# A change to a kernel

A Trainium2 kernel in Tile for eight cores. Each change is traced through the code before it is run; then its result is given, and at the end why.

## The inputs

From the reference program:

~~~python
D_MODEL = 2048
BATCH = 1
SEQ = 256
DEPTH = 1
N_MIXERS = 2
N_A = (DEPTH + N_MIXERS - 1) // N_MIXERS
N_B = DEPTH // N_MIXERS
HEAD_DIM = 64
N_MAPS = D_MODEL // HEAD_DIM
DA_HEADS = N_MAPS // 2
DA_VDIM = 2 * HEAD_DIM
SW_Q_HEADS = N_MAPS
SW_KV_HEADS = 4
SW_WINDOW = 128
BLOCK = 128
NUM_BUCKETS = 32
MAX_DISTANCE = 128
D_FF = 5632
CONV_WIDTH = 3
EPS = 1e-6
kernel_name = "hybrid_diffattn_swa_sink_convffn"
_drawn_inputs = setup_float32
def setup_float32(seed: int = 0) -> dict:
    key = jax.random.key(0)
    ks = jax.random.split(key, 23)
    def nrm(k, shape, scale):
        return jax.random.normal(k, shape, jnp.float32) * scale
    da_w = 2 * DA_HEADS * 2 * HEAD_DIM + DA_HEADS * DA_VDIM
    sw_w = (SW_Q_HEADS + 2 * SW_KV_HEADS) * HEAD_DIM
    return {
        "x": nrm(ks[0], (BATCH, SEQ, D_MODEL), 1.0),
        "rel_table": nrm(ks[1], (NUM_BUCKETS, N_MAPS), 0.5),
        "attn_norm_g": 1.0 + nrm(ks[2], (DEPTH, D_MODEL), 0.02),
        "ffn_norm_g": 1.0 + nrm(ks[3], (DEPTH, D_MODEL), 0.02),
        "da_w_qkv": nrm(ks[4], (N_A, D_MODEL, da_w), D_MODEL ** -0.5),
        "da_w_o": nrm(ks[5], (N_A, DA_HEADS * DA_VDIM, D_MODEL), (DA_HEADS * DA_VDIM) ** -0.5),
        "da_q_gain": 1.0 + nrm(ks[6], (N_A, HEAD_DIM), 0.02),
        "da_k_gain": 1.0 + nrm(ks[7], (N_A, HEAD_DIM), 0.02),
        "da_lam_q1": nrm(ks[8], (N_A, HEAD_DIM), 0.1),
        "da_lam_k1": nrm(ks[9], (N_A, HEAD_DIM), 0.1),
        "da_lam_q2": nrm(ks[10], (N_A, HEAD_DIM), 0.1),
        "da_lam_k2": nrm(ks[11], (N_A, HEAD_DIM), 0.1),
        "da_sub_gain": 1.0 + nrm(ks[12], (N_A, DA_VDIM), 0.02),
        "sw_w_qkv": nrm(ks[13], (N_B, D_MODEL, sw_w), D_MODEL ** -0.5),
        "sw_w_o": nrm(ks[14], (N_B, SW_Q_HEADS * HEAD_DIM, D_MODEL), (SW_Q_HEADS * HEAD_DIM) ** -0.5),
        "sw_q_gain": 1.0 + nrm(ks[15], (N_B, HEAD_DIM), 0.02),
        "sw_k_gain": 1.0 + nrm(ks[16], (N_B, HEAD_DIM), 0.02),
        "sw_sinks": nrm(ks[17], (N_B, SW_Q_HEADS), 1.0),
        "ffn_w_in": nrm(ks[18], (DEPTH, D_MODEL, 2 * D_FF), D_MODEL ** -0.5),
        "ffn_conv_w": nrm(ks[19], (DEPTH, CONV_WIDTH, 2 * D_FF), CONV_WIDTH ** -0.5),
        "ffn_conv_b": nrm(ks[20], (DEPTH, 2 * D_FF), 0.02),
        "ffn_w_out": nrm(ks[21], (DEPTH, D_FF, D_MODEL), D_FF ** -0.5),
    }
def setup_float32(seed=0):
    import zlib
    import numpy as np
    out = dict(_drawn_inputs(seed))
    spreads = {}
    factors = {'ffn_norm_g': 4.816,
     'da_q_gain': 3.904,
     'da_k_gain': 4.201,
     'da_lam_k1': 8.0,
     'da_lam_q2': 8.0,
     'da_sub_gain': 4.448,
     'ffn_conv_b': 4.697}
    for name, (base, spread) in spreads.items():
        noise = np.random.default_rng([zlib.crc32(name.encode()), seed]).standard_normal(out[name].shape)
        drawn = base * np.exp(spread * noise) if base else spread * noise
        out[name] = __import__('jax').numpy.asarray(drawn.astype(out[name].dtype))
    for name, factor in factors.items():
        out[name] = (out[name] * factor).astype(out[name].dtype)
    return out
def setup_inputs():
    return {k: jnp.asarray(v).astype(jnp.bfloat16) for k, v in setup_float32(0).items()}
~~~

## The kernel

This version passes the check below.

~~~python
import numpy as np
import ml_dtypes
import concourse.bass as bass
import concourse.tile as tile
from concourse import mybir
BF = mybir.dt.bfloat16
F32 = mybir.dt.float32
F16 = mybir.dt.float16
ACTF = mybir.ActivationFunctionType
ALU = mybir.AluOpType
AX = mybir.AxisListType
EPS = 1e-6
LAM_INIT = 0.2
GROUPS = [list(range(8))]
OUTSTANDING = 5
def input_shard_spec():
    ax = ("core_a", "core_b", "hbm")
    return {
        "rel_table": (None, ax),
        "ffn_norm_g": (None, ax),
        "da_w_o": (None, None, ax),
        "ffn_w_out": (None, None, ax),
    }
def _onehot_rev():
    d = 255 - np.arange(256)
    df = np.maximum(d, 1).astype(np.float32)
    large = 16 + (np.log(df / np.float32(16)) / np.float32(np.log(8.0)) * np.float32(16)).astype(np.int32)
    b = np.where(d < 16, d, np.minimum(large, 31))
    oh = np.zeros((32, 256), np.float32)
    oh[b, np.arange(256)] = 1.0
    return oh.astype(ml_dtypes.bfloat16)
def kernel(tc, ins, outs):
    nc = tc.nc
    out = outs[0]
    x = ins["x"]
    wqkv = ins["da_w_qkv"]
    w_in = ins["ffn_w_in"]
    act = nc.scalar.activation
    mm = nc.tensor.matmul
    SYNC = mybir.DependencyInfo(mybir.DependencyClass.Sync, mybir.DependencyReason.DATA)
    from contextlib import ExitStack
    with ExitStack() as es:
        sb = es.enter_context(tc.sbuf_pool(name="sb", bufs=1))
        wk2 = es.enter_context(tc.sbuf_pool(name="wk2", bufs=3))
        wp = es.enter_context(tc.sbuf_pool(name="wp", bufs=3))
        psz = es.enter_context(tc.psum_pool(name="psz", bufs=1))
        ps = es.enter_context(tc.psum_pool(name="ps", bufs=7))
        def bank(shape, dtype, name):
            return ps.tile(shape, dtype, name=name, tag="m")
        o_all = [[sb.tile([128, 8, 128], BF, name=f"o_all{t}{h}") for h in range(2)] for t in range(2)]
        h_all = [[sb.tile([128, 8, 128], BF, name=f"h_all{t}{cb}") for cb in range(2)] for t in range(2)]
        ssq_all = [sb.tile([8, 128], F32, name=f"ssq_all{t}") for t in range(2)]
        a_all = [[sb.tile([128, 8, 128], BF, name=f"a_all{j}_{t}") for t in range(2)] for j in range(5)]
        a_half = [sb.tile([128, 4, 128], BF, name=f"a_half_{t}") for t in range(2)]
        FIN = ((0, 0, 256), (1, 0, 192), (1, 192, 256))
        fin = [sb.tile([128, 8, 256], BF, name=f"fin{t}") for t in range(2)]
        landing = [fin[t][:, :, c0:c1] for t, c0, c1 in FIN]
        shared = [*o_all[0], *o_all[1], *h_all[0], *h_all[1], *ssq_all, *[b for a in a_all for b in a], *a_half]
        cc = es.enter_context(
            tc.collective(replica_groups=GROUPS, sems=len(shared) + len(FIN), shared_outs=[t[:] for t in shared] + [t[:] for t in fin])
        )
        sem_of = {id(t): s for t, s in zip(shared, cc.sems)}
        def gather_ap(s, dst, src, pattern="R p f -> S p R f", **kw):
            inc = cc.remote_dma_broadcast_einops(dst, src, remote_sem=s, repeat=pattern, **kw)
            cc.wait_inc(s, inc, acquire=[dst])
        def gather(dst, src, *args, **kw):
            gather_ap(sem_of[id(dst)], dst[:], src, *args, **kw)
        es.enter_context(tc.manual_schedule(engines={mybir.EngineType.PE, mybir.EngineType.SP, mybir.EngineType.Activation, mybir.EngineType.DVE}))
        ones = sb.tile([128, 256], BF, name="ones")
        nc.vector.memset(ones[:], 1.0)
        ident = sb.tile([128, 128], BF, name="ident")
        nc.gpsimd.memset(ident[:], 0.0)
        nc.gpsimd.affine_select(out=ident[:], in_=ident[:], compare_op=ALU.not_equal, fill=1.0, base=0, pattern=[[-1, 128]], channel_multiplier=1)
        anti = sb.tile([128, 128], BF, name="anti")
        nc.gpsimd.memset(anti[:], 0.0)
        nc.gpsimd.affine_select(out=anti[:], in_=anti[:], compare_op=ALU.not_equal, fill=1.0, base=-127, pattern=[[1, 128]], channel_multiplier=1)
        rows1 = sb.tile([32, 128], BF, name="rows1")
        nc.vector.memset(rows1[:], 0.0)
        zt = psz.tile([128, 512], F32, name="zt", tag="z")
        def warm(n, cols=256):
            for _ in range(n):
                mm(zt[:, 0:cols], lhsT=ones[:, 0:128], rhs=ones[:, 0:cols], start=True, stop=True)
        nc.scalar.dma_start(out=rows1[0:16, :], in_=ins["attn_norm_g"][0, :].rearrange("(k p) -> k p", p=128))
        stream = []
        gate = []
        def load(dst, src):
            d = nc.sync.dma_start(out=dst, in_=src)
            if len(stream) >= OUTSTANDING:
                tc.add_manual_dep(d.ins, stream[-OUTSTANDING].ins.name, SYNC, reason="pace the weight stream")
            for g in gate:
                tc.add_manual_dep(d.ins, g.ins.name, SYNC, reason="leave the DMA engines to the exchange")
            stream.append(d)
        x_sb = [sb.tile([128, 2048], BF, name=f"x{t}") for t in range(2)]
        wq_sb, wk_sb, wv_sb = [wp.tile([128, 16, 256], BF, name=n, tag="w") for n in ("wq", "wk", "wv")]
        def load_x(t, hf):
            load(x_sb[t][:, hf * 1024:(hf + 1) * 1024], x[0, t * 128:(t + 1) * 128, hf * 1024:(hf + 1) * 1024])
        load_x(0, 0)
        stream.append(nc.scalar.dma_start(out=x_sb[0][:, 1024:], in_=x[0, 0:128, 1024:]))
        rel_sb = sb.tile([32, 4], BF, name="rel_sb")
        nc.scalar.dma_start(out=rel_sb[:], in_=ins["rel_table"][:, :])
        oh_d = nc.inline_tensor(_onehot_rev(), name="onehot_rev")
        oh = sb.tile([32, 256], BF, name="oh")
        nc.scalar.dma_start(out=oh[:], in_=oh_d[:, :])
        nc.scalar.preload_act_table_set("natural_log_exp_and_others")
        pid = nc.sync.partition_id()
        def load_w(w_sb, base, cs=range(4)):
            for c in cs:
                load(
                    w_sb[:, c * 4:(c + 1) * 4, :],
                    wqkv[0, c * 512:(c + 1) * 512, bass.ds(pid * 256 + base, 256)].rearrange("(k p) n -> p k n", p=128),
                )
        gr_d = nc.dram_tensor("gr_scratch", [4, 384], BF)
        gr_sb = sb.tile([4, 384], BF, name="gr_sb")
        btoe = sb.tile([128, 4, 256], BF, name="btoe")
        xs = sb.tile([128, 2, 256], BF, name="xs")
        winH = sb.tile([128, 16, 128], BF, name="winH")
        wo_sb = sb.tile([128, 16, 256], BF, name="wo")
        wo_v = ins["da_w_o"][0].rearrange("(k p) n -> p k n", p=128)
        winA = sb.tile([128, 16, 512], BF, name="winA")
        winB = sb.tile([128, 16, 896], BF, name="winB")
        w_in_v = w_in[0].rearrange("(k p) n -> p k n", p=128)
        wout_t = [wp.tile([128, 16, 256], BF, name=f"wout{j}", tag="w") for j in range(3)]
        wout_sb = [wout_t[j // 2][:, (j % 2) * 8:(j % 2) * 8 + 8, :] for j in range(5)]
        wouth_sb = wout_t[2][:, 8:12, :]
        w_out_v = ins["ffn_w_out"][0].rearrange("(r c) n -> c r n", c=704)
        def weights():
            for c in range(4):
                yield wo_sb[:, c * 4:(c + 1) * 4, :], wo_v[:, c * 4:(c + 1) * 4, :]
            for w_sb, off, n, width in ((winA, 0, 4, 256), (winB, 256, 2, 448)):
                for k in range(0, 16, n):
                    for g in range(2):
                        yield w_sb[:, k:k + n, g * width:(g + 1) * width], w_in_v[:, k:k + n, bass.ds(pid * 704 + g * 5632 + off, width)]
            for j in range(5):
                for q in range(2):
                    yield wout_sb[j][:, q * 4:(q + 1) * 4], w_out_v[j * 128:(j + 1) * 128, q * 4:(q + 1) * 4]
                    if j < 4:
                        r = j * 2 + q
                        yield wouth_sb[r * 16:(r + 1) * 16], ins["ffn_w_out"][0, r * 704 + 640:(r + 1) * 704].rearrange("(a p) n -> p a n", a=4)
        rest = weights()
        def load_next(n):
            for _, (dst, src) in zip(range(n), rest):
                load(dst, src)
        load_w(wq_sb, 0)
        rows1b = sb.tile([32, 128], BF, name="rows1b")
        nc.gpsimd.memset(rows1b[:], 0.0)
        for k, nm in ((0, "da_q_gain"), (1, "da_k_gain")):
            nc.gpsimd.dma_start(out=rows1b[k:k + 1, :].rearrange("o (t d) -> o t d", t=2), in_=ins[nm][0:1, :].unsqueeze(1).broadcast_to([1, 2, 64]))
        nc.gpsimd.dma_start(out=rows1b[2:3, :], in_=ins["da_sub_gain"][0:1, :])
        nc.gpsimd.dma_start(out=rows1b[3:5, :], in_=ins["ffn_norm_g"][0, :].rearrange("(k p) -> k p", p=128))
        lam_in = sb.tile([1, 4, 64], BF, name="lam_in")
        for k, nm in enumerate(("da_lam_q1", "da_lam_k1", "da_lam_q2", "da_lam_k2")):
            nc.gpsimd.dma_start(out=lam_in[:, k, :], in_=ins[nm][0:1, :])
        gpid = nc.gpsimd.partition_id()
        rows2 = sb.tile([64, 128], BF, name="rows2")
        nc.vector.memset(rows2[:], 0.0)
        cw, cb_ = ins["ffn_conv_w"], ins["ffn_conv_b"]
        for g in range(2):
            for tap in range(3):
                nc.gpsimd.dma_start(out=rows2[g * 20 + tap * 5: g * 20 + tap * 5 + 5, :], in_=cw[0, tap, bass.ds(gpid * 704 + g * 5632, 640)].rearrange("(j c) -> j c", c=128))
            nc.gpsimd.dma_start(out=rows2[g * 20 + 15:g * 20 + 20, :], in_=cb_[0, bass.ds(gpid * 704 + g * 5632, 640)].rearrange("(j c) -> j c", c=128))
            nc.gpsimd.dma_start(out=rows2[40:43, g * 64:(g + 1) * 64], in_=cw[0, :, bass.ds(gpid * 704 + g * 5632 + 640, 64)])
            nc.gpsimd.dma_start(out=rows2[43:44, g * 64:(g + 1) * 64], in_=cb_[0:1, bass.ds(gpid * 704 + g * 5632 + 640, 64)])
        bones = sb.tile([128, 128], BF, name="bones")
        nc.vector.memset(bones[:], 0.0)
        nc.vector.memset(bones[0:64, 0:64], 1.0 / 64)
        nc.vector.memset(bones[64:128, 64:128], 1.0 / 64)
        ones_f = sb.tile([8, 128], F32, name="ones_f")
        nc.vector.memset(ones_f[:], 1.0 / 2048)
        eps_t = sb.tile([128, 2], F32, name="eps_t")
        nc.vector.memset(eps_t[:, 0:1], EPS)
        nc.vector.memset(eps_t[:, 1:2], EPS * EPS)
        ones_v = sb.tile([128, 128], BF, name="ones_v")
        nc.vector.memset(ones_v[:], 1.0 / 128)
        nc.vector.memset(gr_sb[:], -1e30)
        ones_1 = sb.tile([1, 128], F32, name="ones_1")
        nc.vector.memset(ones_1[:], 1.0)
        conv_in = [sb.tile([128, 258], BF, name=f"conv_in{i}") for i in range(11)]
        for t_ in conv_in:
            nc.vector.memset(t_[:, 0:2], 0.0)
        cols1 = sb.tile([128, 32], F32, name="cols1")
        xT = [sb.tile([128, 16, 128], BF, name=f"xT{t}") for t in range(2)]
        scr = sb.tile([128, 1024], BF, name="scr")
        ssq4 = sb.tile([128, 2, 2], F32, name="ssq4")
        msx = sb.tile([128, 2], F32, name="msx")
        rx = sb.tile([128, 2], F32, name="rx")
        emx = sb.tile([128, 2, 128], BF, name="emx")
        def x_tr(t, c):
            pt = bank([128, 4, 128], BF, "pt")
            for k in range(4):
                nc.tensor.transpose(pt[:, k, :], x_sb[t][:, (c * 4 + k) * 128:(c * 4 + k + 1) * 128], ident[:])
            return pt
        def x_ev(t, c, pt, on_act):
            if on_act:
                for k in range(4):
                    act(xT[t][:, c * 4 + k, :], pt[:, k, :], ACTF.Copy, scale=cols1[:, c * 4 + k:c * 4 + k + 1])
            else:
                nc.vector.tensor_tensor(xT[t][:, c * 4:(c + 1) * 4, :], pt[:], cols1[:, c * 4:(c + 1) * 4].unsqueeze(2).broadcast_to([128, 4, 128]), ALU.mult)
        def x_squares(t, hfs=(0, 1)):
            for hf in hfs:
                act(scr[:], x_sb[t][:, hf * 1024:(hf + 1) * 1024], ACTF.Square, accum_out=ssq4[:, hf, t:t + 1])
        scr2 = sb.tile([128, 1024], BF, name="scr2")
        def x_squares_dve(t, hf):
            xs_ = x_sb[t][:, hf * 1024:(hf + 1) * 1024]
            nc.vector.tensor_tensor_reduce(scr2[:], xs_, xs_, 1.0, 0.0, ALU.mult, ALU.add, ssq4[:, hf, t:t + 1])
        def x_stats(t):
            c = slice(t, t + 1)
            nc.vector.tensor_scalar(msx[:, c], ssq4[:, 0, c], ssq4[:, 1, c], 1.0 / 2048, ALU.add, ALU.mult)
            nc.vector.tensor_scalar(emx[:, t, :], ones[:, 0:128], msx[:, c], EPS, ALU.mult, ALU.mult)
        def rsqrt(dst, src, eps=EPS):
            act(dst, src, ACTF.Ln, bias=eps_t[:, 0:1] if eps == EPS else eps_t[:, 1:2])
            act(dst, dst, ACTF.Exp, scale=-0.5)
        def proj(dst, w_sb, t, kts):
            for kt in kts:
                for h in range(2):
                    mm(dst[:, h, :], lhsT=w_sb[:, kt, h * 128:(h + 1) * 128], rhs=xT[t][:, kt, :], start=kt == 0 and h == 0, stop=kt == 15 and h == 1)
        pvv = [None, None]
        def proj_v(t, kts):
            for kt in kts:
                mm(pvv[t][:], lhsT=xT[t][:, kt, :], rhs=wv_sb[:, kt, :], start=kt == 0, stop=kt == 15)
        v_sb = [sb.tile([128, 256], BF, name=f"v_sb{t}") for t in range(2)]
        def v_copy(t):
            nc.vector.tensor_scalar(v_sb[t][:], pvv[t][:], rx[:, t:t + 1], None, ALU.mult)
        class Norm:
            def __init__(self, acc, t, gain, nm):
                self.acc, self.t, self.gain, self.nm = acc, t, gain, nm + str(t)
            def square(self):
                self.sq = sb.tile([128, 2, 128], BF, name="sq" + self.nm)
                act(self.sq[:], self.acc[:], ACTF.Square)
            def var(self):
                self.pv = bank([128, 2, 128], F32, "pv" + self.nm)
                mm(self.pv[:], lhsT=bones[:], rhs=self.sq[:], start=True, stop=False)
                for h in range(2):
                    mm(self.pv[:, h, :], lhsT=emx[:, self.t, :], rhs=ident[:], start=False, stop=h == 1)
            def rstd(self):
                self.rs = sb.tile([128, 2, 128], F32, name="rs" + self.nm)
                rsqrt(self.rs[:], self.pv[:], EPS * EPS)
            def scale(self):
                n_ = sb.tile([128, 2, 128], F16, name="n" + self.nm)
                nc.vector.scalar_tensor_tensor(n_[:], self.acc[:], gains[:, self.gain:self.gain + 1], self.rs[:], ALU.mult, ALU.mult)
                return n_
        qn, kn = [None, None], [None, None]
        sc = [None, None]
        def score_bias(b):
            sc[b] = [bank([128, 2, 128 * (b + 1)], F32, f"s{b}_{m}") for m in range(2)]
            for m in range(2):
                for h in range(2):
                    mm(sc[b][m][:, h, :], lhsT=anti[:], rhs=btoe[:, 2 * h + m, 128 * (1 - b):256], start=h == 0, stop=False)
        def scores(b):
            for h in range(2):
                for kb in range(b + 1):
                    for m in range(2):
                        r = slice(m * 64, m * 64 + 64)
                        mm(sc[b][m][:, h, kb * 128:(kb + 1) * 128], lhsT=qn[b][r, h, :], rhs=kn[kb][r, h, :], start=False, stop=h == 1 and kb == b)
        zsum = [sb.tile([128, 4], F32, name=f"zsum{b}") for b in range(2)]
        nmax = [sb.tile([128, 4], F32, name=f"nmax{b}") for b in range(2)]
        zr = [sb.tile([128, 4], F32, name=f"zr{b}") for b in range(2)]
        pe = [sb.tile([128, 4, 128 * (b + 1)], BF, name=f"pe{b}") for b in range(2)]
        dg = [sb.tile([128, 4, 128], BF, name=f"dg{b}") for b in range(2)]
        def row_max(b, ms=(0, 1)):
            for m in ms:
                nc.vector.tensor_reduce(nmax[b][:, 2 * m:2 * m + 2], sc[b][m][:], axis=AX.X, op=ALU.max, negate=True)
        def exps(b, ms=(0, 1)):
            for m in ms:
                for h in range(2):
                    c = m * 2 + h
                    act(pe[b][:, c, :], sc[b][m][:, h, :], ACTF.Exp, bias=nmax[b][:, c:c + 1], accum_out=zsum[b][:, c:c + 1])
        def diags(b):
            nc.vector.reciprocal(zr[b][:], zsum[b][:])
            for h in range(2):
                act(dg[b][:, h, :], ident[:], ACTF.Copy, scale=zr[b][:, h:h + 1])
                nc.vector.tensor_scalar(dg[b][:, 2 + h, :], ident[:], zr[b][:, 2 + h:3 + h], nlam[:], ALU.mult, ALU.mult)
        po = [None, None]
        aT = [sb.tile([128, 2, b + 1, 128], BF, name=f"aT{b}") for b in range(2)]
        oT = [sb.tile([128, 2, 128], BF, name=f"oT{b}") for b in range(2)]
        ors = [sb.tile([128, 2, 128], F32, name=f"ors{b}") for b in range(2)]
        osq = [sb.tile([128, 2, 128], BF, name=f"osq{b}") for b in range(2)]
        aps = [None, None]
        def combine(b):
            pas = [bank([128, 2 - b, b + 1, 128], F32, f"pa{b}") for _ in range(b + 1)]
            for h in range(2):
                for kb in range(b + 1):
                    for m in range(2):
                        mm(pas[h * b][:, h * (1 - b), kb, :], lhsT=pe[b][:, 2 * m + h, kb * 128:(kb + 1) * 128], rhs=dg[b][:, 2 * m + h, :], start=m == 0, stop=m == 1)
            aps[b] = pas
        def combine_copy(b):
            pas = aps[b]
            if b == 0:
                nc.vector.tensor_copy(aT[0][:], pas[0][:])
            else:
                for h in range(2):
                    nc.vector.tensor_copy(aT[1][:, h:h + 1], pas[h][:])
        def attend(b):
            po[b] = bank([128, 2, 128], F32, f"po{b}")
            for h in range(2):
                for kb in range(b + 1):
                    mm(po[b][:, h, :], lhsT=v_sb[kb][:, h * 128:(h + 1) * 128], rhs=aT[b][:, h, kb, :], start=kb == 0, stop=kb == b)
            act(osq[b][:], po[b][:], ACTF.Square)
        pov_ = [None, None]
        def sub_var(b):
            pov_[b] = bank([128, 2, 128], F32, f"pov{b}")
            mm(pov_[b][:], lhsT=ones_v[:], rhs=osq[b][:], start=True, stop=True)
        def sub_norm(b):
            pov = pov_[b]
            for h in range(2):
                rsqrt(ors[b][:, h, :], pov[:, h, :])
                g = nc.vector.scalar_tensor_tensor(oT[b][:, h, :], po[b][:, h, :], gains[:, 2:3], ors[b][:, h, :], ALU.mult, ALU.mult)
                gather(o_all[b][h], oT[b][:, h, :])
            gate.append(g)
        hT = [sb.tile([128, 2, 128], BF, name=f"hT{t}") for t in range(2)]
        hsq = [sb.tile([128, 2, 128], BF, name=f"hsq{t}") for t in range(2)]
        gains = sb.tile([128, 8], F32, name="gains")
        def o_rhs(t, kt):
            return o_all[t][kt % 2][:, kt // 2, :]
        def h_rhs(t, kt):
            return h_all[t][kt % 2][:, kt // 2, :]
        def out_proj(t, mids=()):
            ph = [bank([128, 128], F32, f"ph{t}{cb}") for cb in range(2)]
            for cb in range(2):
                mm(ph[cb][:], lhsT=xs[:, t, cb * 128:(cb + 1) * 128], rhs=ident[:], start=True, stop=False)
            for i in range(2):
                for cb in range(2):
                    if i * 2 + cb in mids:
                        mids[i * 2 + cb]()
                    for r in range(8):
                        kt = 2 * r + i
                        mm(ph[cb][:], lhsT=wo_sb[:, kt, cb * 128:(cb + 1) * 128], rhs=o_rhs(t, kt), start=False, stop=i == 1 and r == 7)
            hg = sb.tile([128, 2, 128], BF, name=f"hg{t}")
            for cb in range(2):
                g_ = nc.vector.tensor_scalar(hg[:, cb, :], ph[cb][:], gains[:, 3 + cb:4 + cb], None, ALU.mult)
                gather(h_all[t][cb], hg[:, cb, :])
            gate.append(g_)
            phs[t] = ph
        phs = [None, None]
        def out_copies(t):
            ph = phs[t]
            for cb in range(2):
                act(hsq[t][:, cb, :], ph[cb][:], ACTF.Square)
            for cb in range(2):
                act(hT[t][:, cb, :], ph[cb][:], ACTF.Copy)
        def row_sums(t):
            pss = bank([1, 128], F32, f"pss{t}")
            for cb in range(2):
                mm(pss[:], lhsT=ones[:, 0:1], rhs=hsq[t][:, cb, :], start=cb == 0, stop=cb == 1)
            ssq = sb.tile([1, 128], F32, name=f"ssq{t}")
            g_ = nc.vector.tensor_copy(ssq[:], pss[:])
            gather(ssq_all[t], ssq[:], "R p f -> S (R p) f")
            gate.append(g_)
        warm(10)
        p1 = bank([128, 32], BF, "p1")
        nc.tensor.transpose(p1[:], rows1[:], ident[0:32, 0:32])
        nc.vector.tensor_copy(cols1[:], p1[:])
        pts = [x_tr(0, c) for c in range(2)]
        x_ev(0, 0, pts[0], False)
        x_ev(0, 1, pts[1], True)
        load_x(1, 0)
        load_x(1, 1)
        for c in range(2, 4):
            x_ev(0, c, x_tr(0, c), False)
        pr = bank([4, 256], F32, "pr")
        mm(pr[:], lhsT=rel_sb[:], rhs=oh[:], start=True, stop=True)
        nc.vector.tensor_copy(gr_sb[:, 0:256], pr[:])
        load_w(wk_sb, 2048, range(2))
        nc.sync.dma_start(out=gr_d[:, :], in_=gr_sb[:])
        load_w(wk_sb, 2048, range(2, 4))
        base_ap = gr_d[:, :]
        nc.sync.dma_start(out=btoe[:], in_=bass.AP(base_ap.tensor, 0, [[1, 128], [384, 4], [1, 256]]))
        load_w(wv_sb, 4096)
        load(xs[:], x[0, :, bass.ds(pid * 256, 256)].rearrange("(t p) n -> p t n", p=128))
        load_next(9)
        x_squares(0)
        x_stats(0)
        pq0 = bank([128, 2, 128], F32, "pq0")
        proj(pq0, wq_sb, 0, range(16))
        p1b = bank([128, 32], BF, "p1b")
        nc.tensor.transpose(p1b[:], rows1b[:], ident[0:32, 0:32])
        nc.vector.tensor_copy(gains[:, 0:5], p1b[:, 0:5])
        nc.vector.tensor_scalar(gains[:, 0:1], gains[:, 0:1], 0.125, None, ALU.mult)
        nc.vector.tensor_scalar(gains[:, 2:3], gains[:, 2:3], 1.0 - LAM_INIT, None, ALU.mult)
        q0 = Norm(pq0, 0, 0, "q")
        q0.square()
        pts = [x_tr(1, c) for c in range(2)]
        x_ev(1, 0, pts[0], False)
        q0.var()
        x_ev(1, 1, pts[1], False)
        x_squares(1)
        for c in range(2, 4):
            x_ev(1, c, x_tr(1, c), False)
        q0.rstd()
        qn[0] = q0.scale()
        lsum = sb.tile([1, 2], F32, name="lsum")
        lprod = sb.tile([1, 2, 64], F32, name="lprod")
        for k in range(2):
            nc.vector.tensor_tensor(lprod[:, k, :], lam_in[:, 2 * k, :], lam_in[:, 2 * k + 1, :], ALU.mult)
        nc.vector.reduce_sum(lsum[:], lprod[:], axis=AX.X)
        x_stats(1)
        nlam = sb.tile([128, 1], F32, name="nlam")
        pq1 = bank([128, 2, 128], F32, "pq1")
        proj(pq1, wq_sb, 1, range(0, 8))
        pk0 = bank([128, 2, 128], F32, "pk0")
        proj(pk0, wk_sb, 0, range(0, 16))
        act(lsum[:], lsum[:], ACTF.Exp)
        nlam1 = sb.tile([1, 1], F32, name="nlam1")
        nc.vector.tensor_tensor(nlam1[:], lsum[:, 1:2], lsum[:, 0:1], ALU.subtract)
        nc.vector.tensor_scalar(nlam1[:], nlam1[:], -LAM_INIT, None, ALU.add)
        k0 = Norm(pk0, 0, 1, "k")
        k0.square()
        pk1 = bank([128, 2, 128], F32, "pk1")
        proj(pq1, wq_sb, 1, range(8, 12))
        k0.var()
        k0.rstd()
        proj(pq1, wq_sb, 1, range(12, 16))
        q1 = Norm(pq1, 1, 0, "q")
        q1.square()
        proj(pk1, wk_sb, 1, range(0, 4))
        pvv[0] = bank([128, 256], F32, "pvv0")
        proj_v(0, range(0, 4))
        score_bias(0)
        kn[0] = k0.scale()
        scores(0)
        q1.var()
        row_max(0)
        rsqrt(rx[:], msx[:])
        proj_v(0, range(4, 8))
        plam = bank([128, 1], F32, "plam")
        mm(plam[:], lhsT=ones_1[:], rhs=nlam1[:], start=True, stop=True)
        nc.vector.tensor_copy(nlam[:], plam[:])
        exps(0)
        proj(pk1, wk_sb, 1, range(4, 8))
        proj_v(0, range(8, 16))
        diags(0)
        proj(pk1, wk_sb, 1, range(8, 12))
        q1.rstd()
        combine(0)
        proj(pk1, wk_sb, 1, range(12, 16))
        k1 = Norm(pk1, 1, 1, "k")
        k1.square()
        v_copy(0)
        combine_copy(0)
        qn[1] = q1.scale()
        pvv[1] = bank([128, 256], F32, "pvv1")
        attend(0)
        k1.var()
        proj_v(1, range(0, 2))
        sub_var(0)
        score_bias(1)
        proj_v(1, range(2, 16))
        sub_norm(0)
        load_next(4)
        k1.rstd()
        kn[1] = k1.scale()
        scores(1)
        row_max(1)
        exps(1)
        out_proj(0)
        load_next(3)
        diags(1)
        v_copy(1)
        out_copies(0)
        combine(1)
        combine_copy(1)
        row_sums(0)
        p2 = bank([128, 64], BF, "p2")
        nc.tensor.transpose(p2[:], rows2[:], ident[0:64, 0:64])
        cols2 = sb.tile([128, 64], F32, name="cols2")
        nc.vector.tensor_copy(cols2[:], p2[:])
        def norm_1():
            sub_var(1)
            sub_norm(1)
            load_next(4)
        rB = sb.tile([128, 256], F32, name="rB")
        todo = []
        prev = [None, None]
        def flush():
            for b in todo:
                b.s1()
                if prev[0]:
                    prev[0].s2().silu()
                if prev[1]:
                    prev[1].s3()
                prev[0], prev[1] = b, prev[0]
            todo.clear()
        def row_stats(t):
            prs = bank([128, 128], F32, f"prs{t}")
            mm(prs[:], lhsT=ones_f[:], rhs=ssq_all[t][:], start=True, stop=True)
            rsqrt(rB[:, t * 128:(t + 1) * 128], prs[:])
        def up(regions, t, kts, after=()):
            for kt in kts:
                if kt in after:
                    after[kt]()
                for dst, w_sb, col, first, last in regions:
                    mm(dst, lhsT=w_sb[:, kt, col:col + 128], rhs=h_rhs(t, kt), start=first and kt == 0, stop=last and kt == 15)
        COLS = [(winA, 0), (winA, 256), (winA, 128), (winA, 384), (winB, 0), (winB, 448), (winB, 128), (winB, 576), (winB, 256), (winB, 704), (winH, 0)]
        def regions(pu, blocks):
            return [(pu[:, i, :], *COLS[b], i == 0, i == len(blocks) - 1) for i, b in enumerate(blocks)]
        def tap(blk, k):
            if blk == 10:
                return cols2[:, 40 + k:41 + k]
            c = blk % 2 * 20 + k * 5 + blk // 2
            return cols2[:, c:c + 1]
        class Block:
            def __init__(self, j, t, pus):
                self.j, self.t, self.pus = j, t, pus
                self.blks = (10,) if j == 5 else (2 * j, 2 * j + 1)
                self.c = [sb.tile([128, 128], BF, name=f"c{j}_{t}_{i}") for i in range(len(pus))]
                self.lo = 2 + t * 128
            def s1(self):
                lo, t = self.lo, self.t
                for pu, blk, c1 in zip(self.pus, self.blks, self.c):
                    tt = conv_in[blk]
                    nc.vector.tensor_tensor(tt[:, lo:lo + 128], pu, rB[:, t * 128:(t + 1) * 128], ALU.mult)
                    act(c1[:], tt[:, lo:lo + 128], ACTF.Identity, scale=tap(blk, 2), bias=tap(blk, 3))
                return self
            def s2(self):
                for k in (1, 0):
                    for c1, blk in zip(self.c, self.blks):
                        nc.vector.scalar_tensor_tensor(c1[:], conv_in[blk][:, self.lo - 2 + k:self.lo + 126 + k], tap(blk, k), c1[:], ALU.mult, ALU.add)
                return self
            def silu(self):
                n = 64 if self.j == 5 else 128
                if self.j == 5:
                    self.up = wk2.tile([64, 128], BF, name="uph")
                    act(self.up[:], self.c[0][64:128, :], ACTF.Copy)
                else:
                    self.up = self.c[1]
                self.sg = wk2.tile([n, 128], BF, name="sg")
                act(self.sg[:], self.c[0][0:n, :], ACTF.Silu)
                return self
            def s3(self):
                j, t = self.j, self.t
                aj = sb.tile([64 if j == 5 else 128, 128], BF, name=f"aj{j}_{t}")
                nc.vector.tensor_tensor(aj[:], self.sg[:], self.up[:], ALU.mult)
                if j == 5:
                    gather(a_half[t], aj[:], "R (a p) f -> S (R p) a f", sizes={"a": 4})
                else:
                    gather(a_all[j][t], aj[:])
        def ffn_in(t, j, tag):
            n = sum(1 if k == 5 else 2 for k in j)
            pu = bank([128, n, 128], F32, f"pu{tag}{t}")
            blks = [b for k in j for b in ((10,) if k == 5 else (2 * k, 2 * k + 1))]
            it = iter(range(n))
            return regions(pu, blks), [Block(k, t, [pu[:, next(it), :] for _ in range(1 if k == 5 else 2)]) for k in j]
        def out_1():
            out_proj(1)
            load_next(100)
        r, bs = ffn_in(0, (0, 1), "A")
        up(r, 0, (0, 2, 4, 6, 8, 10, 12, 14, 1, 3, 5, 7, 9, 11, 13, 15), {4: lambda: attend(1), 12: norm_1, 1: lambda: row_stats(0)})
        out_proj(1)
        out_copies(1)
        r0, b0 = ffn_in(0, (2, 3), "B")
        r1, b1 = ffn_in(1, (2, 3), "B")
        up(r0, 0, range(0, 6), {3: lambda: row_sums(1)})
        load_next(100)
        for b in bs:
            b.s1()
        for b in bs:
            b.s2()
        r, bs1 = ffn_in(1, (0, 1), "A")
        up(r, 1, range(16), {12: lambda: row_stats(1)})
        up(r0, 0, range(6, 12))
        nc.scalar.preload_act_table(ACTF.Silu)
        for b in bs:
            b.silu().s3()
        todo += bs1
        flush()
        for g in range(2):
            nc.vector.tensor_copy(winH[:, :, g * 64:(g + 1) * 64], winB[:, :, g * 448 + 384:g * 448 + 448])
        up(r1, 1, range(0, 6))
        up(r0, 0, range(12, 16))
        up(r1, 1, range(6, 16))
        todo += b0
        todo += b1[:1]
        for t in range(2):
            for j, tag in ((4, "C"), (5, "H")):
                r, bs = ffn_in(t, (j,), tag)
                up(r, t, range(16))
                todo += bs
            if t == 0:
                todo += b1[1:]
        flush()
        prev[0].s2().silu()
        prev[1].s3()
        prev[0].s3()
        for i, (t, c0, c1) in enumerate(FIN):
            pout = bank([128, c1 - c0], F32, f"pout{i}")
            for cb in range(2):
                lo, hi = max(c0, cb * 128), min(c1, cb * 128 + 128)
                if lo < hi:
                    mm(pout[:, lo - c0:hi - c0], lhsT=hT[t][:, cb, :], rhs=ident[:, lo - cb * 128:hi - cb * 128], start=lo == c0, stop=False)
            for j in range(5):
                for r in range(8):
                    mm(pout[:], lhsT=a_all[j][t][:, r, :], rhs=wout_sb[j][:, r, c0:c1], start=False, stop=False)
            for a in range(4):
                mm(pout[:], lhsT=a_half[t][:, a, :], rhs=wouth_sb[:, a, c0:c1], start=False, stop=a == 3)
            ob = sb.tile([128, c1 - c0], BF, name=f"ob{i}")
            act(ob[:], pout[:], ACTF.Copy)
            gather_ap(cc.sems[len(shared) + i], landing[i], ob[:])
            if i != 1:
                nc.sync.dma_start(out=out[0, t * 128:(t + 1) * 128, :].rearrange("p (r n) -> p r n", r=8), in_=fin[t][:])
~~~

## The check

Each version is built for the chip and then run in the instruction-level simulator with its race detector on. The run must end, and the outputs must be finite and agree with the reference within bounds. A version can fail by a data race, a semaphore race, a deadlock, NaN or inf, wrong values, a read of memory that it has not written, or a refusal by the build. The simulator fills memory that was never written with NaN and refuses most reads of bytes that still belong to an earlier tile. Tile gives a tile its slot at its first write; tiles of one tag take their slots in the order in which the code first writes them, while other ready work may be reordered; a deadlock over slots is found when the kernel is built.

## Change 1, to the kernel above

~~~diff
--- before.py
+++ after.py
@@ -352,21 +352,20 @@
         pts = [x_tr(0, c) for c in range(2)]
         x_ev(0, 0, pts[0], False)
         x_ev(0, 1, pts[1], True)
-        load_x(1, 0)
-        load_x(1, 1)
+        load_w(wk_sb, 2048)
         for c in range(2, 4):
             x_ev(0, c, x_tr(0, c), False)
         pr = bank([4, 256], F32, "pr")
         mm(pr[:], lhsT=rel_sb[:], rhs=oh[:], start=True, stop=True)
         nc.vector.tensor_copy(gr_sb[:, 0:256], pr[:])
-        load_w(wk_sb, 2048, range(2))
         nc.sync.dma_start(out=gr_d[:, :], in_=gr_sb[:])
-        load_w(wk_sb, 2048, range(2, 4))
+        load_x(1, 0)
+        load_x(1, 1)
         base_ap = gr_d[:, :]
         nc.sync.dma_start(out=btoe[:], in_=bass.AP(base_ap.tensor, 0, [[1, 128], [384, 4], [1, 256]]))
         load_w(wv_sb, 4096)
         load(xs[:], x[0, :, bass.ds(pid * 256, 256)].rearrange("(t p) n -> p t n", p=128))
-        load_next(9)
+        load_next(5)
         x_squares(0)
         x_stats(0)
         pq0 = bank([128, 2, 128], F32, "pq0")
@@ -378,13 +377,11 @@
         nc.vector.tensor_scalar(gains[:, 2:3], gains[:, 2:3], 1.0 - LAM_INIT, None, ALU.mult)
         q0 = Norm(pq0, 0, 0, "q")
         q0.square()
-        pts = [x_tr(1, c) for c in range(2)]
-        x_ev(1, 0, pts[0], False)
+        pk0 = bank([128, 2, 128], F32, "pk0")
+        proj(pk0, wk_sb, 0, range(0, 4))
         q0.var()
-        x_ev(1, 1, pts[1], False)
-        x_squares(1)
-        for c in range(2, 4):
-            x_ev(1, c, x_tr(1, c), False)
+        proj(pk0, wk_sb, 0, range(4, 16))
+        rsqrt(rx[:, 0:1], msx[:, 0:1])
         q0.rstd()
         qn[0] = q0.scale()
         lsum = sb.tile([1, 2], F32, name="lsum")
@@ -392,77 +389,82 @@
         for k in range(2):
             nc.vector.tensor_tensor(lprod[:, k, :], lam_in[:, 2 * k, :], lam_in[:, 2 * k + 1, :], ALU.mult)
         nc.vector.reduce_sum(lsum[:], lprod[:], axis=AX.X)
-        x_stats(1)
+        act(lsum[:], lsum[:], ACTF.Exp)
         nlam = sb.tile([128, 1], F32, name="nlam")
-        pq1 = bank([128, 2, 128], F32, "pq1")
-        proj(pq1, wq_sb, 1, range(0, 8))
-        pk0 = bank([128, 2, 128], F32, "pk0")
-        proj(pk0, wk_sb, 0, range(0, 16))
-        act(lsum[:], lsum[:], ACTF.Exp)
         nlam1 = sb.tile([1, 1], F32, name="nlam1")
         nc.vector.tensor_tensor(nlam1[:], lsum[:, 1:2], lsum[:, 0:1], ALU.subtract)
         nc.vector.tensor_scalar(nlam1[:], nlam1[:], -LAM_INIT, None, ALU.add)
         k0 = Norm(pk0, 0, 1, "k")
         k0.square()
-        pk1 = bank([128, 2, 128], F32, "pk1")
-        proj(pq1, wq_sb, 1, range(8, 12))
+        warm(2)
         k0.var()
         k0.rstd()
-        proj(pq1, wq_sb, 1, range(12, 16))
-        q1 = Norm(pq1, 1, 0, "q")
-        q1.square()
-        proj(pk1, wk_sb, 1, range(0, 4))
-        pvv[0] = bank([128, 256], F32, "pvv0")
-        proj_v(0, range(0, 4))
-        score_bias(0)
-        kn[0] = k0.scale()
-        scores(0)
-        q1.var()
-        row_max(0)
-        rsqrt(rx[:], msx[:])
-        proj_v(0, range(4, 8))
         plam = bank([128, 1], F32, "plam")
         mm(plam[:], lhsT=ones_1[:], rhs=nlam1[:], start=True, stop=True)
         nc.vector.tensor_copy(nlam[:], plam[:])
+        pts = [x_tr(1, c) for c in range(2)]
+        x_ev(1, 0, pts[0], False)
+        pts += [x_tr(1, c) for c in range(2, 4)]
+        score_bias(0)
+        kn[0] = k0.scale()
+        x_ev(1, 1, pts[1], True)
+        x_ev(1, 2, pts[2], False)
+        scores(0)
+        pq1 = bank([128, 2, 128], F32, "pq1")
+        proj(pq1, wq_sb, 1, range(0, 8))
+        row_max(0)
+        x_ev(1, 3, pts[3], False)
         exps(0)
-        proj(pk1, wk_sb, 1, range(4, 8))
-        proj_v(0, range(8, 16))
+        pvv[0] = bank([128, 256], F32, "pvv0")
+        proj_v(0, range(0, 8))
+        proj(pq1, wq_sb, 1, range(8, 12))
+        proj_v(0, range(8, 12))
         diags(0)
-        proj(pk1, wk_sb, 1, range(8, 12))
-        q1.rstd()
+        proj(pq1, wq_sb, 1, range(12, 13))
         combine(0)
-        proj(pk1, wk_sb, 1, range(12, 16))
+        proj_v(0, range(12, 16))
+        combine_copy(0)
+        v_copy(0)
+        x_squares(1, (0,))
+        proj(pq1, wq_sb, 1, range(13, 16))
+        attend(0)
+        x_squares_dve(1, 1)
+        q1 = Norm(pq1, 1, 0, "q")
+        q1.square()
+        pk1 = bank([128, 2, 128], F32, "pk1")
+        proj(pk1, wk_sb, 1, range(0, 4))
+        sub_var(0)
+        proj(pk1, wk_sb, 1, range(4, 16))
+        sub_norm(0)
+        load_next(3)
+        x_stats(1)
         k1 = Norm(pk1, 1, 1, "k")
         k1.square()
-        v_copy(0)
-        combine_copy(0)
+        pvv[1] = bank([128, 256], F32, "pvv1")
+        proj_v(1, range(0, 2))
+        q1.var()
+        k1.var()
+        k1.rstd()
+        q1.rstd()
+        rsqrt(rx[:, 1:2], msx[:, 1:2])
+        kn[1] = k1.scale()
         qn[1] = q1.scale()
-        pvv[1] = bank([128, 256], F32, "pvv1")
-        attend(0)
-        k1.var()
-        proj_v(1, range(0, 2))
-        sub_var(0)
         score_bias(1)
-        proj_v(1, range(2, 16))
-        sub_norm(0)
-        load_next(4)
-        k1.rstd()
-        kn[1] = k1.scale()
-        scores(1)
-        row_max(1)
-        exps(1)
-        out_proj(0)
-        load_next(3)
-        diags(1)
-        v_copy(1)
-        out_copies(0)
-        combine(1)
-        combine_copy(1)
-        row_sums(0)
         p2 = bank([128, 64], BF, "p2")
         nc.tensor.transpose(p2[:], rows2[:], ident[0:64, 0:64])
         cols2 = sb.tile([128, 64], F32, name="cols2")
         nc.vector.tensor_copy(cols2[:], p2[:])
+        proj_v(1, range(2, 8))
+        out_proj(0, {2: lambda: scores(1)})
+        load_next(6)
+        row_max(1)
+        exps(1)
+        proj_v(1, range(8, 16))
+        v_copy(1)
+        diags(1)
+        out_copies(0)
+        combine(1)
+        combine_copy(1)
         def norm_1():
             sub_var(1)
             sub_norm(1)
@@ -543,7 +545,7 @@
             out_proj(1)
             load_next(100)
         r, bs = ffn_in(0, (0, 1), "A")
-        up(r, 0, (0, 2, 4, 6, 8, 10, 12, 14, 1, 3, 5, 7, 9, 11, 13, 15), {4: lambda: attend(1), 12: norm_1, 1: lambda: row_stats(0)})
+        up(r, 0, (0, 2, 4, 6, 1, 3, 5, *range(7, 16)), {4: lambda: attend(1), 1: norm_1, 3: lambda: row_sums(0), 15: lambda: row_stats(0)})
         out_proj(1)
         out_copies(1)
         r0, b0 = ffn_in(0, (2, 3), "B")
~~~

### Trace

1. The hunks in order.
 - Loads: all four `wk_sb` chunks go before the `load_x(1, *)` pair, which moves behind the `gr_d` store. `load_next(9)` becomes `load_next(5)`.
 - q0 part: `pk0` (tag "m") is projected in two ranges around `q0.var()`. `rsqrt(rx[:, 0:1], ...)` is early.
 - Middle part: tile 1's transposes, `pq1`, `pvv[0]`, `pk1` and the scores are reordered. `x_squares_dve(1, 1)` and `scr2` come into use. `plam` is early.
 - Block 1: `scores(1)` runs inside `out_proj(0, {2: ...})`. `load_next` is now 3, then 6. `row_sums(0)` leaves this place.
 - FFN A: the `kts` order is new, with callbacks at 4, 1, 3 and 15.

2. Can the weight stream fall behind its readers? `weights()` yields wo 4, winA 8, winB 16, then wout, and `zip(range(n), rest)` ends on the range first, so no item is lost.
 - After `load_next(5)`: wo 4 and winA 1. `out_proj(0)` reads `wo_sb`, all issued.
 - After 3 more: 8. After 6 more: 14, so winA is complete (4+8=12) and winB has 2. The A blocks read only `winA`, all 16 kts, after this.
 - `norm_1` adds 4: 18, so winB has 6 items, k=0, 2, 4 for both g, that is kts 0..5.
 - `up(r0, 0, range(0, 6), ...)` comes before `load_next(100)` and reads kts 0..5 of winB columns 0, 448, 128 and 576. Those lie in g=0 and g=1 for exactly these kts. The count fits with nothing over.

3. Are the accumulation ranges complete? `pk0`: 0-4, 4-16. `pq1`: 0-8, 8-12, 12-13, 13-16. `pk1`: 0-4, 4-16. `pvv[0]`: 0-8, 8-12, 12-16. `pvv[1]`: 0-2, 2-8, 8-16. Each begins at kt 0 with `start` and ends at kt 15 with `stop`. The new FFN list 0,2,4,6,1,3,5,7..15 holds each kt once, 0 first and 15 last, so `start=first and kt == 0` and `stop=last and kt == 15` still bracket it. Groups that are open together lie in separate bank tiles, so the bank-wide clear of `first_mm` in the Trainium skill's PSUM page touches no other group. All four callback keys occur in the list.

4. Can the seven PSUM slots lock? Live tiles are counted at each first write.
 - `pq0`, `p1b`: 2; `p1b` is copied, 1 left. `pk0`: 2; `pvq0`: 3. After `q0.rstd()` and `q0.scale()` only `pk0` is left.
 - `pvk0`: 2, then freed; `plam`: 2, then freed. Two transposes: 3. `x_ev(1, 0, ...)` frees one, and two more make 4 with `pk0`. `score_bias(0)` makes 6, the peak. `k0.scale()`, `x_ev(1, 1)` and `x_ev(1, 2)` leave 3.
 - `pq1`: 4; `x_ev(1, 3)` and `exps(0)` leave 1. `pvv0`: 2, combine: 3. Both copies leave 1. `po0`: 2, `pk1`: 3, `pov0`: 4; `sub_norm(0)` leaves 2.
 - `pvv1`, `pvq1`, `pvk1`: 5. The two scales leave 1. `score_bias(1)`: 3, `p2`: 4 and back to 3, `ph00` and `ph01`: 5. `exps(1)`, `v_copy(1)` and `out_copies(0)` empty them. `combine(1)`: 2, freed.
 - FFN A: `pu` 1, `po1` 2, `pov1` 3, freed; `pss0` and `prs0` one at a time.
 
 The count never passes 7, and every release stands earlier in the code than the write that would need it. Four engines follow program order, so no cycle forms.

5. Strict rotation would be another matter: `pvq1` would be the seventh after `pq1`, whose reader `q1.scale()` needs `pvq1`. The old code has the same distance (pq1, pk0, pk1, pvk0, pvv0, s0_0, s0_1, pvq1) and builds, and slots come from a free pool, so the live count of step 4 governs.

6. Is each moved read preceded by its writer?
 - `rsqrt(rx[:, 0:1], msx[:, 0:1])`: `x_stats(0)` wrote column 0. `v_copy(0)` reads only `rx[:, 0:1]`. Column 1 is written after `x_stats(1)` and before `v_copy(1)`.
 - `q1.var()` and `k1.var()` read `emx[:, 1, :]`; `x_stats(1)` stands before both.
 - `x_stats(1)` reads `ssq4[:, 0, 1]` from `x_squares(1, (0,))` and `ssq4[:, 1, 1]` from `x_squares_dve(1, 1)`. Both halves are present.
 - `pq1` kts 0-7 need `x_ev(1, 0)` and `x_ev(1, 1)`, both earlier; kts 8 on follow `x_ev(1, 2)` and `x_ev(1, 3)`.
 - `diags(0)` reads `nlam`, copied from `plam` earlier; `act(lsum...)` precedes the subtract.
 - `scores(1)` runs at i=1, cb=0 and reads `qn[1]`, `kn[1]` and `kn[0]`, all scaled before. `row_max(1)` comes after `out_proj(0)` returns.

7. Is the new instruction legal? `nc.vector.tensor_tensor_reduce(scr2[:], xs_, xs_, 1.0, 0.0, ALU.mult, ALU.add, ssq4[:, hf, t:t + 1])` has two bf16 SBUF inputs that start at partition 0, so the Vector page's mixed-quadrant hang does not apply. The sum lands in float32; only the discarded products are bf16. The scale 1.0 and seed 0.0 give a plain sum of squares. The argument order cannot be read from the printed lines, and the Trainium skill does not give this call. That leaves some risk.

8. Does `scr2` overflow SBUF if it takes its 2 KiB only now? A tile sum gives about 203,000 bytes with `scr2`, against about 208 KiB (212,992). Nearly 10 KB is left.

9. `gr_d` to `btoe`: two paced loads stood between the store and the read before, and two stand there now. The pacing never named the store, since it is not in `stream`, so the order rests on the tracked DRAM tensor that the code reaches through `base_ap.tensor`. That order is untouched.

10. Exchange order: o0, h0, o1, ssq0, h1, ssq1. Every destination in this list has its own semaphore through `sem_of` and is used once, and every core runs the same order. `row_sums(0)` at kt 3 reads `hsq[0]` from `out_copies(0)`. `row_stats(0)` at kt 15 follows that gather, and `rB[:, 0:128]` is first read in `b.s1()`. Loads that `norm_1` issues wait only on gates already traced. The wout slots are written by `load_next(100)`, after the last reads of wq, wk and wv.

11. `x_ev(1, 1, pts[1], True)` lets ScalarE read one bank while VectorE reads others; each transpose has its own padded bank, so no collision arises.

12. Weighing: no fault was found. The riskiest new access is the winB read at kts 0..5 after exactly 18 loads, closed by `load_next(4)` in `norm_1` at kt 1. What remains is the unseen signature of `tensor_tensor_reduce`. The forecast is a pass.

Verdict before the run: it passes the check (chance of passing: 84 in 100).

### Result

The version passed the check.

## Why change 1 passed

A near version read memory that it had not written, or went out of bounds:

~~~text
concourse.bass_interp.WorkerFailure: Worker process crashed during simulation: 1 (exit code 1), 2 (exit code 1), 3 (exit code 1), 4 (exit code 1), 6 (exit code 1), 7 (exit code 1), 8 (exit code 1)
Worker 1 raised RuntimeError: Attempt to read data for sbuf tensor winB_174 (id: 47) accessed memory that's uninitialized
(The other workers' errors are in this exception's `raised`, and on stderr.)
~~~

From that version to this one:

~~~diff
--- before.py
+++ after.py
@@ -457,5 +457,5 @@
         proj_v(1, range(2, 8))
         out_proj(0, {2: lambda: scores(1)})
-        load_next(4)
+        load_next(6)
         row_max(1)
         exps(1)
~~~

The tightest place is the weight stream. `weights()` yields 4 `wo` loads, 8 `winA` loads and then `winB` in steps of two kts, one load for each `g`. The reader `up(r0, 0, range(0, 6), {3: lambda: row_sums(1)})` stands before `load_next(100)`, so its `winB` rows must come from the earlier calls.

This version issues 5 + 3 + 6 + 4 = 18 loads by then, the last four in `norm_1`. Twelve fill `wo` and `winA`; six fill `winB` at k = 0, 2, 4 for both halves, which is kts 0 to 5, exactly what is read. The kernel before the change had 9 + 4 + 3 + 4 = 20, or kts 0 to 7.

The near version has `load_next(4)` in place of `load_next(6)`: 16 loads, four of them `winB`, kts 0 to 3. Kts 4 and 5 are then read before any code writes them, and the load that would fill them comes later in the code. This fits the message's uninitialized read of "sbuf tensor winB_174". The message names the tensor but not the reading instruction; every other reader of `winB` stands after `load_next(100)`, so this `up` call is the one refused.

The deciding count comes from the code; the refusal of an unwritten read comes from the message.

On a chip. No chip run of this version is shown, and a pass in the simulator leaves that open.

The trace in hindsight. Step 2 decided it: it counts 18 loads, finds `winB` kts 0 to 5 and matches them to `range(0, 6)`. Step 12 names that same read as the riskiest.

Step 5 lists the old order as "pq1, pk0, pk1, pvk0"; by first write it is pq1, pk0, pvk0, pk1, because `k0.var()` stands before the first `proj(pk1, ...)`. The distance to `pvq1` stays seven, so its conclusion stands.

Step 3 says that groups open together lie in separate bank tiles. The two `h` halves of a `proj` tile, and the regions of one `pu` tile, are open together in one bank; they are safe because only the first matmul into that tile carries `start`, and the others find their bits clear and overwrite.

Step 7 left the argument order of `tensor_tensor_reduce` open, a call whose signature is not printed; the pass shows that the build accepts it and that its values agree in the simulator. The SBUF sum in step 8 recounts to about 202,000 bytes before padding, consistent with its estimate.

To carry over. When a change re-splits the counts of a lazy load generator, add up the items issued before each reader and translate them into the rows that reader touches, since a load issued later in the code cannot fill an earlier read.
